# A change to a kernel

A Trainium2 kernel in Tile. Each change is traced through the code before it is run; then its result is given, and at the end why.

## The reference

~~~python
import numpy as np
def setup_inputs():
    B, S, D = 8, 2048, 2048
    return {
        "x": np.random.randn(B, S, D).astype(np.float32),
        "w": np.random.randn(D, D).astype(np.float32),
    }
def reference(x, w):
    cs = np.cumsum(x, axis=1)
    diff = cs - np.concatenate([np.zeros((cs.shape[0], 1, cs.shape[2]), dtype=np.float32), cs[:, :-1, :]], axis=1)
    return np.matmul(diff, w).astype(np.float32)
import numpy as _np_drawn
_drawn = setup_inputs
def setup_inputs():
    _np_drawn.random.seed(236103818)
    return _drawn()
~~~

## The kernel

This version passes the check below.

~~~python
from contextlib import ExitStack
import concourse.bass as bass
import concourse.tile as tile
from concourse import bass_isa, bass_utils, mybir
from concourse._compat import with_exitstack
from concourse.bass import ds, ts
from concourse.masks import make_identity
@with_exitstack
def kernel_body(
    ctx: ExitStack,
    tc: tile.TileContext,
    x: bass.AP,
    w: bass.AP,
    out: bass.AP,
):
    nc = tc.nc
    P = 128
    B, S, D = x.shape
    M = B * S
    K = D
    N = D
    KO = K // P
    KH = KO // 2
    NH = N // 2
    NB = 512
    f16 = mybir.dt.float16
    bf16 = mybir.dt.bfloat16
    f32 = mybir.dt.float32
    ADD = mybir.AluOpType.add
    SUB = mybir.AluOpType.subtract
    MUL = mybir.AluOpType.mult
    MAX = mybir.AluOpType.max
    AX = mybir.AxisListType
    COPY = mybir.ActivationFunctionType.Copy
    ABS = mybir.ActivationFunctionType.Abs
    TOP = 4096.0
    ROW = 16000.0
    TINY = 1e-30
    EARLY = 3
    PLAIN = EARLY + 1
    KQ = KO // 4
    x2 = x.rearrange("b s d -> (b s) d")
    out2 = out.rearrange("b s d -> (b s) d")
    const = ctx.enter_context(tc.tile_pool(name="const", bufs=1))
    W = [const.tile([P, 4 * NH], f32, name=f"W{k}") for k in range(KH)]
    whole = [t.rearrange("p (a h n) -> p a h n", a=2, h=2) for t in W]
    pieces = [
        t.bitcast(f16).rearrange("p (i n j c) -> p i j n c", i=4, j=2, c=NB) for t in W
    ]
    B11, T1, B12, T2, B21, T3, B22, T4 = (
        [p[:, i // 2, i % 2] for p in pieces] for i in range(8)
    )
    wmax = const.tile([P, 2 * KO], f32, name="wmax")
    wred = const.tile([P, 1], f32, name="wred")
    uw = const.tile([P, 1], f32, name="uw")
    uinv = const.tile([P, 1], f32, name="uinv")
    fin = ctx.enter_context(tc.tile_pool(name="fin", bufs=2))
    small = ctx.enter_context(tc.tile_pool(name="small", bufs=3))
    xhpool = ctx.enter_context(tc.tile_pool(name="xh", bufs=2))
    xtpool = ctx.enter_context(tc.tile_pool(name="xT", bufs=2))
    psum = ctx.enter_context(tc.tile_pool(name="ps", bufs=1, space=bass.MemoryType.PSUM))
    def bring(t0, count):
        xf = [fin.tile([P, K], f32, name="fin") for _ in range(count)]
        for r in range(count):
            nc.sync.dma_start(xf[r], x2[ds((t0 + r) * P, P), :])
        return xf
    def prepare(xf):
        m = small.tile([P, 2], f32, name="m")
        sx = small.tile([P, 2], f32, name="sx")
        xT = xtpool.tile([P, 2, KO, P], f16, name="xT")
        for r in range(len(xf)):
            mr, sr = m[:, r : r + 1], sx[:, r : r + 1]
            xh = xhpool.tile([P, K], f16, name="xh")
            nc.scalar.activation(xh, xf[r], ABS, accum_out=mr)
            nc.vector.tensor_scalar(mr, mr, TINY, 1.0 / ROW, MAX, MUL)
            nc.vector.reciprocal(sr, mr)
            nc.scalar.activation(xh, xf[r], COPY, scale=sr)
            nc.sync.dma_start_transpose(xT[:, r], xh)
        return m, xT
    def unscale(m, count):
        u = small.tile([P, 2], f32, name="u")
        nc.vector.tensor_scalar(u[:, :count], m[:, :count], uw, None, MUL)
        return u
    with tc.tile_pool(name="ring", bufs=7) as ring, tc.tile_pool(
        name="o", bufs=3
    ) as opool, tc.tile_pool(name="first", bufs=1) as first:
        eye = first.tile([P, P], f32, name="eye")
        make_identity(nc, eye)
        xP = first.tile([P, EARLY, KO, P], bf16, name="xP")
        def resting(q, r):
            return whole[KH - 1 - q][:, r // 2, 1, ds(r % 2 * NB, NB)]
        def load_x(q):
            for r in range(EARLY):
                nc.sync.dma_start(
                    resting(q, r), x2[ds(r * P, P), ds(q * KQ * P, KQ * P)]
                )
        def turn(t, xf, i):
            v = psum.tile([P, NB], f32, name=f"V{i % 2}")
            for kk in range(KQ):
                at = ds(kk * P, P)
                nc.tensor.transpose(v[:, at], xf[:, at], eye)
            t = t.rearrange("p k m -> p (k m)")
            if i % 2 == 0:
                nc.scalar.copy(t, v)
            else:
                nc.vector.tensor_copy(t, v)
        def turn_x(q):
            for r in range(EARLY):
                turn(xP[:, r, ds(q * KQ, KQ), :], resting(q, r), q * EARLY + r)
        wb = {}
        def fetch(h, ko):
            wt = whole[ko % KH][:, ko // KH, h, :]
            nc.sync.dma_start(wt, w[ds(ko * P, P), ds(h * NH, NH)])
        def taken(h, ko):
            wt = whole[ko % KH][:, ko // KH, h, :]
            i = h * KO + ko
            b = wb[h, ko] = ring.tile([P, NH], bf16, name="wb")
            nc.scalar.copy(b, wt)
            nc.vector.tensor_reduce(
                wmax[:, i : i + 1], wt, AX.X, MAX, apply_absolute_value=True
            )
        def plain(h, r, ko):
            for n in range(NH // NB):
                nc.tensor.matmul(
                    ps[r][:, ds(n * NB, NB)],
                    xP[:, r, ko, :],
                    wb[h, ko][:, ds(n * NB, NB)],
                    start=(ko == 0),
                    stop=(ko == KO - 1),
                )
        def put(c, rows, columns):
            nc.gpsimd.dma_start(out2[rows, columns], c)
        def plain_out(h, r):
            c = opool.tile([P, NH], f32, name="o")
            if r % 2 == 0:
                nc.scalar.copy(c, ps[r])
            else:
                nc.vector.tensor_copy(c, ps[r])
            done.append((c, ds(r * P, P), ds(h * NH, NH)))
        load_x(0)
        done = []
        for h in range(2):
            ps = [psum.tile([P, NH], f32, name=n) for n in ("X", "Y", "Z")]
            for ko in range(KO - KQ):
                if h == 0 and ko % KQ == 2:
                    load_x(ko // KQ + 1)
                fetch(h, ko)
                if h == 0 and ko % KQ == 0 and ko == 0:
                    turn_x(0)
                taken(h, ko)
                for r in range(EARLY):
                    plain(h, r, ko)
                if h == 0 and ko % KQ == 2:
                    turn_x(ko // KQ + 1)
            if h == 1:
                late = bring(EARLY, 1)
            for ko in range(KO - KQ, KO):
                fetch(h, ko)
            for ko in range(KO - KQ, KO):
                taken(h, ko)
            if h == 1:
                late_x = xtpool.tile([P, 2, KO, P], bf16, name="xT")[:, 0]
                for q in range(4):
                    turn(late_x[:, ds(q * KQ, KQ), :], late[0][:, ds(q * NB, NB)], q)
                nc.vector.tensor_reduce(wred, wmax, AX.X, MAX)
                last = nc.gpsimd.partition_all_reduce(uw, wred, P, bass_isa.ReduceOp.max)
                nc.vector.tensor_scalar(uw, uw, TINY, 1.0 / TOP, MAX, MUL)
                nc.vector.reciprocal(uinv, uw)
                with tc.issue_after(last.ins):
                    for c, rows, columns in done:
                        put(c, rows, columns)
                done = []
            for r in range(EARLY):
                for ko in range(KO - KQ, KO):
                    plain(h, r, ko)
                plain_out(h, r)
        for c, rows, columns in done:
            put(c, rows, columns)
        def block(dst, a, h, k, engine):
            src = whole[k][:, a, h, :].rearrange("p (n c) -> p n c", c=NB)
            if engine is nc.vector:
                nc.vector.tensor_scalar(dst[k], src, uinv, None, MUL)
            else:
                nc.scalar.activation(dst[k], src, COPY, scale=uinv)
        def less(dst, p, q):
            for k in range(KH):
                nc.vector.tensor_tensor(dst[k], p[k], q[k], SUB)
        for k in range(KH):
            block(B11, 0, 0, k, nc.vector if k % 4 == 3 else nc.scalar)
            block(B12, 0, 1, k, nc.vector)
        ready = prepare(bring(PLAIN, 2))
        for k in range(KH):
            block(B21, 1, 0, k, nc.vector)
            block(B22, 1, 1, k, nc.scalar)
        V = [psum.tile([P, NB], f32, name=f"V{n}") for n in range(2)]
        X = psum.tile([P, NH], f32, name="X")
        for a in range(2):
            for h in range(2):
                for k in range(KH):
                    for n in range(NH // NB):
                        nc.tensor.matmul(
                            X[:, ds(n * NB, NB)] if h else V[n],
                            late_x[:, a * KH + k, :],
                            ((B11, B12), (B21, B22))[a][h][k][:, n, :],
                            start=(a == 0 and k == 0),
                            stop=(a == 1 and k == KH - 1),
                        )
        rows = ds(EARLY * P, P)
        for n in range(2):
            c = opool.tile([P, NH], f32, name="o")
            nc.scalar.activation(c[:, :NB], V[n], COPY, scale=uw)
            put(c[:, :NB], rows, ds(n * NB, NB))
        c = opool.tile([P, NH], f32, name="o")
        nc.scalar.activation(c, X, COPY, scale=uw)
        put(c, rows, ds(NH, NH))
        less(T1, B12, B11)
        less(T2, B22, T1)
        less(T3, B22, B12)
        less(T4, B21, T2)
    class Part:
        def __init__(self, ap):
            self.all = ap
        def __getitem__(self, k):
            return self.all[:, k // 4, ds(k % 4 * P, P)]
    cpool = ctx.enter_context(tc.tile_pool(name="C", bufs=1))
    dpool = ctx.enter_context(tc.tile_pool(name="D", bufs=2))
    def product(ps, a, b, first):
        for k in range(KH):
            for n in range(NH // NB):
                nc.tensor.matmul(
                    ps[:, ds(n * NB, NB)],
                    a[k],
                    b[k][:, n, :],
                    start=(first and k == 0),
                    stop=(k == KH - 1),
                    skip_group_check=True,
                )
    for t0 in range(PLAIN, M // P, 2):
        m, xT = ready if t0 == PLAIN else prepare(bring(t0, 2))
        u = unscale(m, 2)
        x0, x1 = xT[:, 0], xT[:, 1]
        u0, u1 = u[:, 0:1], u[:, 1:2]
        A11, A12, A21, A22 = (
            Part(t[:, ds(h * KH, KH), :].rearrange("p (n k) m -> p n (k m)", n=2))
            for t in (x0, x1)
            for h in range(2)
        )
        at = KH // 2 * (t0 // 2 % 2)
        S1, S2, S3, S4 = (Part(B12[at + i]) for i in range(4))
        nc.vector.tensor_tensor(S1.all, A21.all, A22.all, ADD)
        nc.vector.tensor_tensor(S2.all, S1.all, A11.all, SUB)
        nc.vector.tensor_tensor(S3.all, A11.all, A21.all, SUB)
        nc.vector.tensor_tensor(S4.all, A12.all, S2.all, SUB)
        X = psum.tile([P, NH], f32, name="X")
        Y = psum.tile([P, NH], f32, name="Y")
        Z = psum.tile([P, NH], f32, name="Z")
        C11, C12, C22 = (
            cpool.tile([P, NH], f32, name=n) for n in ("C11", "C12", "C22")
        )
        C21 = dpool.tile([P, NH], f32, name="C21")
        def add(dst, ps, scale, other):
            nc.vector.scalar_tensor_tensor(dst, ps, scale, other, MUL, ADD)
        r0, r1 = ds(t0 * P, P), ds((t0 + 1) * P, P)
        product(X, A11, B11, True)
        nc.scalar.activation(C12, X, COPY, scale=u0)
        nc.scalar.activation(C21, X, COPY, scale=u1)
        product(Z, S1, T1, True)
        add(C22, Z, u1, C21)
        product(Y, S2, T2, True)
        add(C12, Y, u0, C12)
        product(Z, S4, B22, False)
        add(C12, Z, u0, C12)
        nc.sync.dma_start(out2[r0, NH:], C12)
        product(Y, S3, T3, False)
        add(C22, Y, u1, C22)
        nc.sync.dma_start(out2[r1, NH:], C22)
        product(X, A12, B21, False)
        nc.scalar.activation(C11, X, COPY, scale=u0)
        nc.sync.dma_start(out2[r0, :NH], C11)
        product(Y, A22, T4, False)
        add(C21, Y, u1, C21)
        nc.sync.dma_start(out2[r1, :NH], C21)
_INS = ['x', 'w']
_OUTS = [((8, 2048, 2048), 'float32')]
def kernel(**inputs):
    import numpy as _np
    import concourse.bacc as _bacc
    import concourse.tile as _tile
    from concourse import mybir as _mybir
    from concourse.bass_utils import run_bass_kernel_spmd as _run
    nc = _bacc.Bacc("TRN2", target_bir_lowering=False, num_devices=1)
    arrays, args = {}, []
    for name in _INS:
        a = _np.ascontiguousarray(inputs[name])
        if a.dtype.kind in "iu":
            a = a.astype(_np.int64)
        arrays[f"in_{name}_dram"] = a
        args.append(nc.dram_tensor(f"in_{name}_dram", a.shape, _mybir.dt.from_np(a.dtype), kind="ExternalInput").ap())
    for i, (shape, dtype) in enumerate(_OUTS):
        dt = _mybir.dt.from_np(_np.dtype(dtype))
        args.append(nc.dram_tensor(f"out_{i}_dram", shape, dt, kind="ExternalOutput").ap())
    with _tile.TileContext(nc) as tc:
        kernel_body(tc, *args)
    r = _run(nc, [arrays], core_ids=[0])
    got = tuple(r.results[0][f"out_{i}_dram"] for i in range(len(_OUTS)))
    return got[0]
~~~

## The check

Each version is built for the chip and then run in the instruction-level simulator with its race detector on. The run must end, and the outputs must be finite and agree with the reference within bounds. A version can fail by a data race, a semaphore race, a deadlock, NaN or inf, wrong values, a read of memory that it has not written, or a refusal by the build. The simulator fills memory that was never written with NaN and refuses most reads of bytes that still belong to an earlier tile. Tile gives a tile its slot at its first write; tiles of one tag take their slots in the order in which the code first writes them, while other ready work may be reordered; a deadlock over slots is found when the kernel is built.

## Change 1, to the kernel above

~~~diff
--- before.py
+++ after.py
@@ -33,8 +33,8 @@
     AX = mybir.AxisListType
     COPY = mybir.ActivationFunctionType.Copy
     ABS = mybir.ActivationFunctionType.Abs
-    TOP = 4096.0
-    ROW = 16000.0
+    TOP = 2048.0
+    ROW = 4000.0
     TINY = 1e-30
     EARLY = 3
     PLAIN = EARLY + 1
@@ -56,34 +56,38 @@
     uinv = const.tile([P, 1], f32, name="uinv")
     fin = ctx.enter_context(tc.tile_pool(name="fin", bufs=2))
     small = ctx.enter_context(tc.tile_pool(name="small", bufs=3))
-    xhpool = ctx.enter_context(tc.tile_pool(name="xh", bufs=2))
-    xtpool = ctx.enter_context(tc.tile_pool(name="xT", bufs=2))
+    xtpools = [
+        ctx.enter_context(tc.tile_pool(name=f"xT{r}", bufs=2 + r)) for r in range(2)
+    ]
     psum = ctx.enter_context(tc.tile_pool(name="ps", bufs=1, space=bass.MemoryType.PSUM))
-    def bring(t0, count):
-        xf = [fin.tile([P, K], f32, name="fin") for _ in range(count)]
-        for r in range(count):
-            nc.sync.dma_start(xf[r], x2[ds((t0 + r) * P, P), :])
-        return xf
-    def prepare(xf):
-        m = small.tile([P, 2], f32, name="m")
-        sx = small.tile([P, 2], f32, name="sx")
-        xT = xtpool.tile([P, 2, KO, P], f16, name="xT")
-        for r in range(len(xf)):
-            mr, sr = m[:, r : r + 1], sx[:, r : r + 1]
-            xh = xhpool.tile([P, K], f16, name="xh")
-            nc.scalar.activation(xh, xf[r], ABS, accum_out=mr)
-            nc.vector.tensor_scalar(mr, mr, TINY, 1.0 / ROW, MAX, MUL)
-            nc.vector.reciprocal(sr, mr)
-            nc.scalar.activation(xh, xf[r], COPY, scale=sr)
-            nc.sync.dma_start_transpose(xT[:, r], xh)
+    def bring(t):
+        xf = fin.tile([P, K], f32, name="fin")
+        return xf, nc.sync.dma_start(xf, x2[ds(t * P, P), :])
+    def measure(t, xf):
+        m = small.tile([P, 1], f32, name="m")
+        xT = xtpools[t % 2].tile([P, KO, P], f16, name=f"xT{t % 2}")
+        return m, xT, nc.scalar.activation(
+            xT.rearrange("p k m -> p (k m)"), xf, ABS, accum_out=m
+        )
+    def invert(m):
+        s = small.tile([P, 1], f32, name="s")
+        nc.vector.tensor_scalar(m, m, TINY, 1.0 / ROW, MAX, MUL)
+        return s, nc.vector.reciprocal(s, m)
+    def narrow(xf, s):
+        xh = xf.bitcast(f16)[:, :K]
+        return xh, nc.scalar.activation(xh, xf, COPY, scale=s)
+    def prepare(t):
+        xf, _ = bring(t)
+        m, xT, _ = measure(t, xf)
+        s, _ = invert(m)
+        xh, _ = narrow(xf, s)
+        nc.sync.dma_start_transpose(xT, xh)
         return m, xT
-    def unscale(m, count):
-        u = small.tile([P, 2], f32, name="u")
-        nc.vector.tensor_scalar(u[:, :count], m[:, :count], uw, None, MUL)
-        return u
     with tc.tile_pool(name="ring", bufs=7) as ring, tc.tile_pool(
         name="o", bufs=3
-    ) as opool, tc.tile_pool(name="first", bufs=1) as first:
+    ) as opool, tc.tile_pool(name="first", bufs=1) as first, tc.tile_pool(
+        name="pv", bufs=1, space=bass.MemoryType.PSUM
+    ) as pvpool:
         eye = first.tile([P, P], f32, name="eye")
         make_identity(nc, eye)
         xP = first.tile([P, EARLY, KO, P], bf16, name="xP")
@@ -95,7 +99,7 @@
                     resting(q, r), x2[ds(r * P, P), ds(q * KQ * P, KQ * P)]
                 )
         def turn(t, xf, i):
-            v = psum.tile([P, NB], f32, name=f"V{i % 2}")
+            v = pvpool.tile([P, NB], f32, name=f"V{i % 2}")
             for kk in range(KQ):
                 at = ds(kk * P, P)
                 nc.tensor.transpose(v[:, at], xf[:, at], eye)
@@ -153,15 +157,15 @@
                 if h == 0 and ko % KQ == 2:
                     turn_x(ko // KQ + 1)
             if h == 1:
-                late = bring(EARLY, 1)
+                late, _ = bring(EARLY)
             for ko in range(KO - KQ, KO):
                 fetch(h, ko)
             for ko in range(KO - KQ, KO):
                 taken(h, ko)
             if h == 1:
-                late_x = xtpool.tile([P, 2, KO, P], bf16, name="xT")[:, 0]
+                late_x = xtpools[0].tile([P, KO, P], bf16, name="xT0")
                 for q in range(4):
-                    turn(late_x[:, ds(q * KQ, KQ), :], late[0][:, ds(q * NB, NB)], q)
+                    turn(late_x[:, ds(q * KQ, KQ), :], late[:, ds(q * NB, NB)], q)
                 nc.vector.tensor_reduce(wred, wmax, AX.X, MAX)
                 last = nc.gpsimd.partition_all_reduce(uw, wred, P, bass_isa.ReduceOp.max)
                 nc.vector.tensor_scalar(uw, uw, TINY, 1.0 / TOP, MAX, MUL)
@@ -188,11 +192,11 @@
         for k in range(KH):
             block(B11, 0, 0, k, nc.vector if k % 4 == 3 else nc.scalar)
             block(B12, 0, 1, k, nc.vector)
-        ready = prepare(bring(PLAIN, 2))
+        got = {PLAIN: prepare(PLAIN), PLAIN + 1: prepare(PLAIN + 1)}
         for k in range(KH):
             block(B21, 1, 0, k, nc.vector)
             block(B22, 1, 1, k, nc.scalar)
-        V = [psum.tile([P, NB], f32, name=f"V{n}") for n in range(2)]
+        V = [pvpool.tile([P, NB], f32, name=f"V{n}") for n in range(2)]
         X = psum.tile([P, NH], f32, name="X")
         for a in range(2):
             for h in range(2):
@@ -222,8 +226,38 @@
             self.all = ap
         def __getitem__(self, k):
             return self.all[:, k // 4, ds(k % 4 * P, P)]
-    cpool = ctx.enter_context(tc.tile_pool(name="C", bufs=1))
-    dpool = ctx.enter_context(tc.tile_pool(name="D", bufs=2))
+    class Quarter:
+        def __init__(self, ap):
+            self.all = ap
+        def __getitem__(self, k):
+            return self.all[:, ds(k * P, P)]
+    inpool = ctx.enter_context(tc.tile_pool(name="inner", bufs=1))
+    def blocks_of(b, name):
+        i = inpool.tile([P, 3, 4, NB], f16, name=name)
+        Q1, Q2, Q4 = ([i[:, j, k, :] for k in range(4)] for j in range(3))
+        t11, t12, t21, t22 = (
+            [t[:, n, :] for t in b[4 * a : 4 * a + 4]] for a in range(2) for n in range(2)
+        )
+        for dst, p, q in ((Q1, t12, t11), (Q2, t22, Q1), (t12, t22, t12), (Q4, t21, Q2)):
+            for k in range(4):
+                nc.vector.tensor_tensor(dst[k], p[k], q[k], SUB)
+        return t11, t21, t22, Q1, Q2, t12, Q4
+    in2 = blocks_of(B21, "in2")
+    in4 = blocks_of(T4, "in4")
+    class Part:
+        def __init__(self, ap):
+            self.all = ap
+        def __getitem__(self, k):
+            return self.all[:, k // 4, ds(k % 4 * P, P)]
+        def half(self, n):
+            return Quarter(self.all[:, n, :])
+    class Quarter:
+        def __init__(self, ap):
+            self.all = ap
+        def __getitem__(self, k):
+            return self.all[:, ds(k * P, P)]
+    cpool = ctx.enter_context(tc.tile_pool(name="C", bufs=4))
+    psum4 = ctx.enter_context(tc.tile_pool(name="ps4", bufs=1, space=bass.MemoryType.PSUM))
     def product(ps, a, b, first):
         for k in range(KH):
             for n in range(NH // NB):
@@ -235,51 +269,172 @@
                     stop=(k == KH - 1),
                     skip_group_check=True,
                 )
-    for t0 in range(PLAIN, M // P, 2):
-        m, xT = ready if t0 == PLAIN else prepare(bring(t0, 2))
-        u = unscale(m, 2)
-        x0, x1 = xT[:, 0], xT[:, 1]
-        u0, u1 = u[:, 0:1], u[:, 1:2]
-        A11, A12, A21, A22 = (
-            Part(t[:, ds(h * KH, KH), :].rearrange("p (n k) m -> p n (k m)", n=2))
-            for t in (x0, x1)
+    def product_in(ps, a, b, first):
+        for k in range(4):
+            nc.tensor.matmul(
+                ps, a[k], b[k], start=(first and k == 0), stop=(k == 3), skip_group_check=True
+            )
+    last = {}
+    def after(engine, ask):
+        if engine in last:
+            with tc.issue_after(last[engine].ins):
+                said = ask()
+        else:
+            said = ask()
+        last[engine] = said[-1] if isinstance(said, tuple) else said
+        return said
+    def both(ps):
+        return ps.unsqueeze(1).to_broadcast([P, 2, NB])
+    def halves(c):
+        return c.rearrange("p (n c) -> p n c", c=NB)
+    def keep(dst, ps, scale):
+        after("act", lambda: nc.scalar.activation(dst, ps, COPY, scale=scale))
+    def add(dst, ps, scale):
+        after(
+            "dve", lambda: nc.vector.scalar_tensor_tensor(dst, ps, scale, dst, MUL, ADD)
+        )
+    def put(c, t, h):
+        after(
+            "sp", lambda: nc.sync.dma_start(out2[ds(t * P, P), ds(h * NH, NH)], c)
+        )
+    def total(dst, p, q, op):
+        after("dve", lambda: nc.vector.tensor_tensor(dst.all, p.all, q.all, op))
+    def new_c():
+        return cpool.tile([P, NH], f32, name="c")
+    def double(name):
+        return (psum4 if name == "V" else psum).tile([P, NH], f32, name=name)
+    END = M // P
+    units = {}
+    came = {}
+    def fetch_x(t):
+        if t < END:
+            came[t], _ = after("sp", lambda: bring(t))
+    def ready(t):
+        if t >= END:
+            return
+        xf = came.pop(t)
+        m, xT, _ = after("act", lambda: measure(t, xf))
+        s, _ = after("dve", lambda: invert(m))
+        xh, _ = after("act", lambda: narrow(xf, s))
+        after("sp", lambda: nc.sync.dma_start_transpose(xT, xh))
+        got[t] = m, xT
+    def unit(t):
+        u = small.tile([P, 1], f32, name="u")
+        after("dve", lambda: nc.vector.tensor_scalar(u, got[t][0], uw, None, MUL))
+        return u
+    def parts(t):
+        xT = got[t][1]
+        return [
+            Part(xT[:, ds(h * KH, KH), :].rearrange("p (n k) m -> p n (k m)", n=2))
             for h in range(2)
-        )
-        at = KH // 2 * (t0 // 2 % 2)
-        S1, S2, S3, S4 = (Part(B12[at + i]) for i in range(4))
-        nc.vector.tensor_tensor(S1.all, A21.all, A22.all, ADD)
-        nc.vector.tensor_tensor(S2.all, S1.all, A11.all, SUB)
-        nc.vector.tensor_tensor(S3.all, A11.all, A21.all, SUB)
-        nc.vector.tensor_tensor(S4.all, A12.all, S2.all, SUB)
-        X = psum.tile([P, NH], f32, name="X")
-        Y = psum.tile([P, NH], f32, name="Y")
-        Z = psum.tile([P, NH], f32, name="Z")
-        C11, C12, C22 = (
-            cpool.tile([P, NH], f32, name=n) for n in ("C11", "C12", "C22")
-        )
-        C21 = dpool.tile([P, NH], f32, name="C21")
-        def add(dst, ps, scale, other):
-            nc.vector.scalar_tensor_tensor(dst, ps, scale, other, MUL, ADD)
-        r0, r1 = ds(t0 * P, P), ds((t0 + 1) * P, P)
-        product(X, A11, B11, True)
-        nc.scalar.activation(C12, X, COPY, scale=u0)
-        nc.scalar.activation(C21, X, COPY, scale=u1)
-        product(Z, S1, T1, True)
-        add(C22, Z, u1, C21)
-        product(Y, S2, T2, True)
-        add(C12, Y, u0, C12)
-        product(Z, S4, B22, False)
-        add(C12, Z, u0, C12)
-        nc.sync.dma_start(out2[r0, NH:], C12)
-        product(Y, S3, T3, False)
-        add(C22, Y, u1, C22)
-        nc.sync.dma_start(out2[r1, NH:], C22)
-        product(X, A12, B21, False)
-        nc.scalar.activation(C11, X, COPY, scale=u0)
-        nc.sync.dma_start(out2[r0, :NH], C11)
-        product(Y, A22, T4, False)
-        add(C21, Y, u1, C21)
-        nc.sync.dma_start(out2[r1, :NH], C21)
+        ]
+    def sums(t0):
+        A11, A12 = parts(t0)
+        A21, A22 = parts(t0 + 1)
+        S1, S2, S4 = (Part(B12[3 * (t0 // 2 % 2) + j]) for j in range(3))
+        total(S1, A21, A22, ADD)
+        total(A21, A11, A21, SUB)
+        total(S2, S1, A11, SUB)
+        total(S4, A12, S2, SUB)
+        return S1, S2, A21, S4
+    def sums_in(a, b):
+        a11, a12, a21, a22 = a.half(0), a.half(1), b.half(0), b.half(1)
+        s1, s2, s3, s4 = (Quarter(B12[6 + j // 2][:, j % 2, :]) for j in range(4))
+        total(s1, a21, a22, ADD)
+        total(s3, a11, a21, SUB)
+        total(s2, s1, a11, SUB)
+        total(s4, a12, s2, SUB)
+        return a11, a12, a22, s1, s2, s3, s4
+    def group(t0, X, Y, Z, V):
+        g, h = t0, t0 + 2
+        q, e = V[:, :NB], V[:, NB:]
+        A11g, A12g = parts(g)
+        A11h, A12h = parts(h)
+        ug, uh = unit(g), unit(h)
+        a11, a12, a22, s1, s2, s3, s4 = sums_in(A12g, A12h)
+        t11, t21, t22, Q1, Q2, Q3, Q4 = in2
+        product(X, A11g, B11, True)
+        Cg = new_c()
+        keep(Cg, X, ug)
+        product(Y, A11h, B11, True)
+        Ch = new_c()
+        keep(Ch, Y, uh)
+        Sg = sums(g)
+        y, z = Z[:, :NB], Z[:, NB:]
+        product_in(q, a11, t11, True)
+        add(Cg[:, :NB], q, ug)
+        product_in(y, a12, t21, True)
+        add(Cg[:, :NB], y, ug)
+        product_in(e, s1, Q1, True)
+        product_in(q, s2, Q2, False)
+        add(Cg[:, NB:], q, ug)
+        ready(h + 1)
+        product_in(z, s4, t22, True)
+        add(Cg[:, NB:], z, ug)
+        add(Cg[:, NB:], e, ug)
+        put(Cg, g, 0)
+        product_in(y, a22, Q4, True)
+        add(Ch[:, :NB], y, uh)
+        add(Ch[:, NB:], e, uh)
+        product_in(q, s3, Q3, False)
+        add(halves(Ch), both(q), uh)
+        put(Ch, h, 0)
+        ready(g + 4)
+        def rest(t, X, S):
+            S1, S2, S3, S4 = S
+            u0, u1 = (ug, vg) if t == g else (uh, vh)
+            product(X, S2, T2, False)
+            C12 = new_c()
+            keep(C12, X, u0)
+            product(Z, S1, T1, True)
+            C22 = new_c()
+            keep(C22, Z, u1)
+            if t == g:
+                ready(h + 4)
+            else:
+                ready(g + 5)
+            product(X, S3, T3, False)
+            add(C22, X, u1)
+            put(C22, t + 1, 1)
+            product(Z, S4, B22, False)
+            add(C12, Z, u0)
+            put(C12, t, 1)
+        vg = unit(g + 1)
+        Sh = sums(h)
+        vh = unit(h + 1)
+        fetch_x(h + 4)
+        fetch_x(g + 5)
+        rest(g, X, Sg)
+        A22g, A22h = parts(g + 1)[1], parts(h + 1)[1]
+        a11, a12, a22, s1, s2, s3, s4 = sums_in(A22g, A22h)
+        fetch_x(h + 5)
+        rest(h, Y, Sh)
+        fetch_x(g + 8)
+        t11, t21, t22, Q1, Q2, Q3, Q4 = in4
+        Cg, Ch = new_c(), new_c()
+        product_in(q, a11, t11, True)
+        keep(Cg[:, :NB], q, vg)
+        product_in(X[:, :NB], a12, t21, False)
+        product_in(e, s1, Q1, True)
+        product_in(q, s2, Q2, False)
+        keep(Cg[:, NB:], q, vg)
+        product_in(X[:, NB:], s4, t22, False)
+        add(Cg[:, NB:], e, vg)
+        add(Cg, X, vg)
+        put(Cg, g + 1, 0)
+        product_in(Y[:, :NB], a22, Q4, False)
+        product_in(q, s3, Q3, False)
+        keep(halves(Ch), both(q), vh)
+        add(Ch[:, NB:], e, vh)
+        add(Ch, Y, vh)
+        put(Ch, h + 1, 0)
+    order = "XYZ"
+    for t in (PLAIN + 2, PLAIN + 3, PLAIN + 4):
+        fetch_x(t)
+    ready(PLAIN + 2)
+    for t0 in range(PLAIN, END, 4):
+        group(t0, *(double(n) for n in order), double("V"))
+        order = order[2] + order[:2]
 _INS = ['x', 'w']
 _OUTS = [((8, 2048, 2048), 'float32')]
 def kernel(**inputs):
~~~

### Trace

1. The diff in order.
- TOP 4096→2048 and ROW 16000→4000: scale constants.
- xh pool removed. xT splits into pools xT0 (2 slots) and xT1 (3 slots), each tile [P, KO, P].
- `bring`, `measure`, `invert`, `narrow` and `prepare` handle one row tile. `narrow` writes f16 over the first half of its own `fin` tile.
- V0/V1 move to pool `pv`, which closes with the ring scope.
- `late`, `late_x`, `got` and `V` follow the new names.
- `blocks_of` builds inner operands `in2`, `in4` (pool `inner`) and overwrites parts of B21 and T4.
- C pool becomes tag `c`, 4 slots. PSUM pool `ps4` has tag V of [P, NH].
- `after` chains act, dve and sp instructions with `tc.issue_after`.
- The main loop becomes `group`, four row tiles a trip, with a prefetch before it.

2. Space, in bytes per partition.
- Lasting: W 8×16384=131072; fin 2×8192=16384; xT0 8192; xT1 12288. Sum 167936.
- First scope: ring 14336, o 12288, first 512+12288=12800. Sum 39424, total 207360.
- Second scope: inner 2×12288=24576, C 16384. Sum 40960, total 208896.
- Constants (128 for wmax, three tiles padded to 32) and nine small slots of 32 add about 512, giving 209408. The usable space is about 208 KiB, so both fit.
- PSUM: X, Y, Z take 6 banks. V0 and V1 take 2 and close before the 2-bank `V` opens: 8 of 8.

3. Does the inner recursion overflow f16? `uinv` bounds weights by 2048. T4 is at most 4×2048=8192 and Q4 of it at most 32768, below 65504. With a row's absolute sum near 1634, an x of 4.5 becomes about 11. No overflow.

4. `xh = xf.bitcast(f16)[:, :K]` with `nc.scalar.activation(xh, xf, COPY, scale=s)`: output element i sits at byte 2i, input at 4i, so an ascending stream writes no later input. The consequence for slots matters more: `xh` is part of the `fin` tile, so its last reader is `nc.sync.dma_start_transpose(xT, xh)`. A `fin` slot now frees only when that DMA completes. The old kernel's last reader of `fin` was the scalar copy.

5. xT slots. xT0 is written by late_x, 4, 6, 8, 10. Tile 6 needs late_x's slot, whose matmuls come earlier. Tile 8 needs tile 4's; `sums(g)`, `sums_in` and `product_in(y, a12, ...)` are all written before `ready(g + 4)`. Tile 10 needs tile 6's; `Sh = sums(h)` precedes `rest(g, X, Sg)`. xT1 holds 5, 7, 9, and 11 takes 5's, finished in the previous trip. These slots turn over.

6. `fin` slots, 2 of them, by hand.
- `late` (tile 3): slot a. Tile 4: slot b. Tile 5: slot a after the turns of tile 3.
- `prepare(4)` and `prepare(5)` write their transposes outside `after`, before the prefetch; both slots can free.
- Then `for t in (PLAIN + 2, PLAIN + 3, PLAIN + 4): fetch_x(t)` writes tiles 6, 7 and 8.
- Tile 6 takes the slot of 4, tile 7 the slot of 5. Tile 8 needs the slot of 6 or 7.
- The readers of 6 are in `ready(PLAIN + 2)`, after the loop. The readers of 7 are in `ready(h + 1)` within the first group.

7. Can the scheduler move the transpose of 6 ahead of the load of 8? `fetch_x` calls `after("sp", lambda: bring(t))`. `bring` returns `(xf, dma)` and `last[engine] = said[-1]` stores the DMA. After the third fetch, `last["sp"]` is the load of tile 8. `ready(6)` ends with `after("sp", lambda: nc.sync.dma_start_transpose(xT, xh))`, which runs under `tc.issue_after(last[engine].ins)` with that load. Load and transpose are on the same engine, so the edge applies: transpose 6 is issued after load 8.

8. The cycle follows. Load 8 is the first write of its tile and must wait for a freed `fin` slot. Tile 6 is released only after transpose 6. Transpose 6 is ordered behind load 8. Tile 7 offers no escape: its transpose is chained behind transpose 6 on sp. The act and dve steps of `ready(6)` can run, but they do not release the tile, because the transpose still reads `xh`. The edge being NoSync does not help: it still fixes the issue order, and load 8 would hold the queue in front of the very transpose it awaits.

9. Is this peculiar to the start? In the first group the order would be ready(7), ready(8), fetch 10, fetch 9, ready(10), fetch 11, ready(9), fetch 12. At most two `fin` tiles are outstanding there, which matches 2 slots. Only the prologue has three loads before the first transpose.

10. Remaining places. `rest(g)` and `rest(h)` continue X and Y with `first` False after `keep`, accumulating by design. B12 scratch uses indices 0–5 for the outer sums and 6–7 for the inner ones, after T3 has consumed B12. `both(q)` and `halves(Ch)` are both [P, 2, 512], with `q` the sole PSUM tensor input of that vector instruction. B21's overwritten `t12` is Q3, and T4's likewise. The redefined `last`, `put` and classes are bound before use. No earlier refusal appears in these lines.

11. Weighing: the cycle between load 8, the `fin` slot and transpose 6 depends on no timing; it arises on every schedule that respects the traced edges. Slot deadlocks are found while building, before any arithmetic fault could be seen. The forecast is a deadlock over the two `fin` slots in the prologue.

Verdict before the run: it deadlocks (chance of passing: 5 in 100).

### Result

The version deadlocked.

~~~text
DeadlockException: Deadlock detected!
Tile fin_773 (needed by I-774, InstDMACopy from kernel.py::65) is waiting for a slot of tag 'fin' (without tag= or offset=, a tile's tag is its name) of pool 'fin' (bufs=2); all of that tag's slots are held by fin_769, fin_771.
If the tiles on a line above must be live at the same time, raise bufs= for their tag or give some of them another tag.
  line 457, in kernel: with _tile.TileContext(nc) as tc:
~~~

## Trying a fix

Steps 6 to 8 found it: fin_773 is tile 8, I-774 its load, and fin_769 and fin_771 are tiles 6 and 7. Load 8 must follow `ready(PLAIN + 2)`. Likewise tag `u`: `vh` needs a fourth slot while `ug`, `uh`, `vg` live, and `rest(g)`'s adds are chained behind it.

~~~diff
--- before.py
+++ after.py
@@ -56,5 +56,5 @@
     uinv = const.tile([P, 1], f32, name="uinv")
     fin = ctx.enter_context(tc.tile_pool(name="fin", bufs=2))
-    small = ctx.enter_context(tc.tile_pool(name="small", bufs=3))
+    small = ctx.enter_context(tc.tile_pool(name="small", bufs=4))
     xtpools = [
         ctx.enter_context(tc.tile_pool(name=f"xT{r}", bufs=2 + r)) for r in range(2)
@@ -430,7 +430,8 @@
         put(Ch, h + 1, 0)
     order = "XYZ"
-    for t in (PLAIN + 2, PLAIN + 3, PLAIN + 4):
+    for t in (PLAIN + 2, PLAIN + 3):
         fetch_x(t)
     ready(PLAIN + 2)
+    fetch_x(PLAIN + 4)
     for t0 in range(PLAIN, END, 4):
         group(t0, *(double(n) for n in order), double("V"))
~~~

Transpose 6 now precedes load 8 on sp, so at most two `fin` tiles wait for a transpose, there and in every group. Four `u` slots hold `ug`, `uh`, `vg` and `vh`. Three more small slots of 32 bytes bring 209408 to 209504, below about 212,800; a third `fin` slot would not fit. The `m`, `xT`, `c` and PSUM turnovers hold in program order. A numeric fault or a further hidden one remains the risk, judged small. Chance of passing: 85 in 100.

The patched version passed the check.

The run confirms that the two hunks together are enough for the check; neither ran alone, so the need for a fourth `u` slot rests on the code. The patched version was not run on a chip. The patch cures both cycles by order and by one more slot per `small` tag. It gives up the early issue of load 8, which now follows transpose 6; the rest of the change stands, and no other place to mend shows.

## Why change 1 failed

A slot passes on only after its tile's last reader, and an `issue_after` edge keeps a later reader behind an earlier wait on the same engine. Both rules are Tile's, and the first cycle is the one that the trace found. Before the change the scalar copy into a separate `xh` ended the use of a `fin` tile, each trip loaded two tiles, and no such chain ran through the main loop.

The tag `u` follows the same rule (its hunk was not run alone): the old loop made one two-column `u` a trip, while `group` makes four. The tag `m` would fit in 3: `ug` and `uh` are the last readers of the `m` of tiles 4 and 6, and free slots for tiles 7 and 8.

On a chip. The build stops while the instructions are being ordered, so no program exists and nothing reaches a chip.

The trace in hindsight. Steps 6 to 8 decided it and hold. Recounted: 167936 + 40960 = 208896, plus 512 is 209408; T4 at most 8192 and Q4 32768; the `fin` order of step 9 holds at most two tiles. The trace counted `small` only as "nine small slots" and never ran its slots by hand, so it missed the further cycle over `u`, which the patched version does not have. The first result settled the `fin` cycle and said nothing of step 10's arithmetic, since the build stopped first; the passing run of the patched version bears those lines out.

To carry over. When a change chains instructions per engine with `issue_after`, count for each tag the first writes that come before the oldest tile's last reader in that chain, the small scale tags included. A tile reused in place through `bitcast` is held until the reader of the alias has run.
